# A change to a kernel

A Trainium2 kernel in Tile for eight cores. Each change is traced through the code before it is run; then its result is given, and at the end why.

## The inputs

From the reference program:

~~~python
D_MODEL = 1024
BATCH = 1
SEQ = 512
DEPTH = 1
N_MIXERS = 2
MEM_LEN = 256
D_FF = 2752
LN_EPS = 1e-5
ALPHA = (2 * DEPTH) ** 0.25
BETA_INIT = (8 * DEPTH) ** -0.25
GDN_HEADS = 6
GDN_DK = 128
GDN_DV = 128
GDN_W = GDN_HEADS * GDN_DV
GDN_CONV = 4
GDN_CHUNK = 64
DSA_HEADS = 12
DSA_DH = 64
DSA_W = DSA_HEADS * DSA_DH
DSA_KV_RANK = 256
IDX_HEADS = 8
IDX_DIM = 64
TOPK_MAX = 256
Q_BLOCK = 128
MEM_HEADS = 4
MEM_DH = 64
MEM_W = MEM_HEADS * MEM_DH
GDN_IN = 4 * GDN_W + 2 * GDN_HEADS + MEM_W
DSA_IN = DSA_W + DSA_KV_RANK + IDX_HEADS * IDX_DIM + IDX_DIM + IDX_HEADS + MEM_W
MIX_OUT = GDN_W + MEM_W
kernel_name = "hybrid_gdn_dsa_macaron_deepnorm"
~~~

The reference program's inputs, by name, type and shape, before any split over the cores:

~~~text
x: bfloat16 [1, 512, 1024]
mem: bfloat16 [1, 256, 1024]
l0_ffn1_w_in: bfloat16 [1024, 5504]
l0_ffn1_w_out: bfloat16 [2752, 1024]
l0_ln1_g: bfloat16 [1024]
l0_ln1_b: bfloat16 [1024]
l0_w_in: bfloat16 [1024, 3340]
l0_conv_w: bfloat16 [4, 2304]
l0_a_log: bfloat16 [6]
l0_dt_bias: bfloat16 [6]
l0_onorm_g: bfloat16 [128]
l0_w_mem_kv: bfloat16 [1024, 512]
l0_w_o: bfloat16 [1024, 1024]
l0_ln2_g: bfloat16 [1024]
l0_ln2_b: bfloat16 [1024]
l0_ffn2_w_in: bfloat16 [1024, 5504]
l0_ffn2_w_out: bfloat16 [2752, 1024]
l0_ln3_g: bfloat16 [1024]
l0_ln3_b: bfloat16 [1024]
l1_ffn1_w_in: bfloat16 [1024, 5504]
l1_ffn1_w_out: bfloat16 [2752, 1024]
l1_ln1_g: bfloat16 [1024]
l1_ln1_b: bfloat16 [1024]
l1_w_in: bfloat16 [1024, 1864]
l1_kv_norm_g: bfloat16 [256]
l1_w_uk: bfloat16 [12, 64, 256]
l1_w_uv: bfloat16 [12, 256, 64]
l1_kidx_ln_g: bfloat16 [64]
l1_kidx_ln_b: bfloat16 [64]
l1_w_mem_kv: bfloat16 [1024, 512]
l1_w_o: bfloat16 [1024, 1024]
l1_ln2_g: bfloat16 [1024]
l1_ln2_b: bfloat16 [1024]
l1_ffn2_w_in: bfloat16 [1024, 5504]
l1_ffn2_w_out: bfloat16 [2752, 1024]
l1_ln3_g: bfloat16 [1024]
l1_ln3_b: bfloat16 [1024]
~~~

## The kernel

This version passes the check below.

~~~python
import numpy as np
import ml_dtypes
from concourse import mybir, bass
ALPHA = 2.0 ** 0.25
G = [list(range(8))]
F32 = mybir.dt.float32
BF = mybir.dt.bfloat16
ACT = mybir.ActivationFunctionType
OP = mybir.AluOpType
AX = mybir.AxisListType
ET_ = mybir.EngineType
ALL = ("core_a", "core_b", "hbm")
FF = 344
KTS = [(0, 128), (128, 128), (256, 88)]
NLVL = 7
KORD = [(b, h) for b in range(4) for h in range(2)]
def input_shard_spec():
    return {
        "l0_ffn1_w_out": (ALL, None),
        "l0_ffn2_w_out": (ALL, None),
    }
def _consts():
    p = np.arange(128)
    ident = np.eye(128, dtype=np.float32)
    mask = (p[:, None] <= p[None, :]).astype(np.float32)
    lm = []
    for lv in range(NLVL):
        b = 1 << lv
        j, i = p[:, None], p[None, :]
        lm.append(((j // (2 * b) == i // (2 * b)) & ((j // b) % 2 == 0) & ((i // b) % 2 == 1)).astype(np.float32))
    sel = np.zeros((128, 4, 64), np.float32)
    for c in range(4):
        for r in range(8):
            for t in range(16):
                sel[r * 16 + t, c, c * 16 + t] = 0.5
    a_hi = np.float32(ml_dtypes.bfloat16(ALPHA))
    z128 = np.zeros((128, 128), np.float32)
    res = [z128, ident * a_hi, z128, ident * (ALPHA - a_hi), z128]
    cb = np.concatenate([ident, mask] + lm + [sel.reshape(128, 256), np.full((128, 128), 1 / 128), np.full((128, 128), 1 / 1024)] + res, axis=1).astype(ml_dtypes.bfloat16)
    same = (p[:, None] % 64) == (p[None, :] % 64)
    pm = np.where(same, 0.5, 0.0)
    cf = np.concatenate([mask, pm, np.ones((128, 128))], axis=1).astype(np.float32)
    return cb, cf
def kernel(tc, ins, outs):
    nc = tc.nc
    pid = nc.partition_id()
    head = pid % 6
    cb_np, cf_np = _consts()
    cb_d = nc.inline_tensor(cb_np, name="cbf")
    cf_d = nc.inline_tensor(cf_np, name="cff")
    with tc.sbuf_pool(name="w", bufs=1) as wp, tc.sbuf_pool(name="s", bufs=1) as sp, \
            tc.psum_pool(name="pa", bufs=8) as pa, \
            tc.manual_schedule(engines={ET_.PE, ET_.Activation, ET_.DVE}):
        def A(shape=(128, 512), dt=F32, name="a"):
            return pa.tile(list(shape), dt, name=name, tag="a")
        def B(shape=(128, 512), dt=F32, name="b"):
            return pa.tile(list(shape), dt, name=name, tag="a")
        mm = nc.tensor.matmul
        nc.scalar.preload_act_table(ACT.Silu)
        cb = wp.tile([128, cb_np.shape[1]], BF, name="cb")
        nc.sync.dma_start(out=cb[:, 0:128], in_=cb_d[:, 0:128])
        x_d = ins["x"][0]
        xs = [sp.tile([128, 1024], BF, name=f"xs{c}", tag=f"xs{c}") for c in range(4)]
        xv = x_d.rearrange("(s c t) d -> c s t d", s=8, c=4)
        for c in range(4):
            nc.sync.dma_start(out=xs[c][:], in_=xv[c])
        def load_wi(name, split):
            w = wp.tile([128, 8, 2 * FF], BF, name=name)
            src = ins[name].rearrange("(k p) f -> p k f", p=128)
            n = 8 // split
            for s in range(split):
                nc.sync.dma_start(out=w[:, s * n:(s + 1) * n, 0:FF], in_=src[:, s * n:(s + 1) * n, bass.ds(pid * FF, FF)])
                nc.sync.dma_start(out=w[:, s * n:(s + 1) * n, FF:2 * FF], in_=src[:, s * n:(s + 1) * n, bass.ds(pid * FF + 2752, FF)])
            return w
        def load_wo(name):
            w = wp.tile([128, 3, 1024], BF, name=name)
            nc.sync.dma_start(out=w[:, 0:2, :], in_=ins[name][0:256, :].rearrange("(k p) f -> p k f", p=128))
            nc.sync.dma_start(out=w[0:88, 2, :], in_=ins[name][256:344, :])
            return w
        wi1 = load_wi("l0_ffn1_w_in", 2)
        cw_s = sp.tile([12, 128], BF, name="cw_s")
        for j in range(4):
            nc.sync.dma_start(out=cw_s[j * 3:(j + 1) * 3, :], in_=ins["l0_conv_w"].rearrange("j (w f) -> j w f", w=3)[j, :, bass.ds(head * 128, 128)])
        wo1 = load_wo("l0_ffn1_w_out")
        nc.sync.dma_start(out=cb[:, 128:], in_=cb_d[:, 128:])
        cf = wp.tile([128, cf_np.shape[1]], F32, name="cf")
        nc.sync.dma_start(out=cf[:], in_=cf_d[:, :])
        idb = cb[:, 0:128]
        mask01 = cb[:, 128:256]
        lmask = [cb[:, 256 + 128 * l:384 + 128 * l] for l in range(NLVL)]
        so = 256 + 128 * NLVL
        sel = [cb[:, so + c * 64: so + (c + 1) * 64] for c in range(4)]
        o128, o1024 = cb[:, so + 256:so + 384], cb[:, so + 384:so + 512]
        ro = so + 512
        aI = [cb[:, ro + 128 + 256 * i:ro + 256 + 256 * i] for i in range(2)]
        aIw = [[cb[:, ro + 128 + 256 * i:ro + 384 + 256 * i], cb[:, ro + 256 * i:ro + 256 + 256 * i]] for i in range(2)]
        tri, pmm, ones_f = [cf[:, 128 * i:128 * (i + 1)] for i in range(3)]
        onesb = wp.tile([128, 1], BF, name="onesb")
        nc.gpsimd.memset(onesb[:], 1.0)
        eps5 = wp.tile([128, 1], F32, name="eps5")
        nc.gpsimd.memset(eps5[:], 1e-5)
        phalf = wp.tile([128, 4], F32, name="phalf")
        nc.gpsimd.memset(phalf[:], 0.5)
        epsq = wp.tile([128, 1], F32, name="epsq")
        nc.gpsimd.memset(epsq[:], 1e-6 * 128e-5)
        xres = sp.tile([128, 512], BF, name="xres")
        for h in range(2):
            nc.sync.dma_start(out=xres[h * 64:(h + 1) * 64, :], in_=x_d[bass.ds(pid * 64, 64), h * 512:(h + 1) * 512])
        def load_ln(i, hold):
            g = wp.tile([128, 2, 512], BF, name=f"ln{i}")
            for h in range(2):
                hold(g[h * 64:h * 64 + 1, 0, 0:1])
                hold(g[h * 64:h * 64 + 1, 1, 0:1])
            for j, nm in enumerate(("g", "b")):
                d = ins[f"l0_ln{i}_{nm}"]
                for h in range(2):
                    nc.sync.dma_start(out=g[h * 64:(h + 1) * 64, j, :], in_=d[h * 512:(h + 1) * 512].unsqueeze(0).to_broadcast([64, 512]))
            return g
        lnr_s = sp.tile([32, 128], BF, name="lnr_s")
        for i, nm in enumerate(("ln1_g", "ln1_b", "ln2_g", "ln2_b")):
            nc.sync.dma_start(out=lnr_s[i * 8:(i + 1) * 8, :], in_=ins["l0_" + nm].rearrange("(k p) -> k p", p=128))
        mem_s = sp.tile([128, 2, 1024], BF, name="mem_s")
        nc.sync.dma_start(out=mem_s[:], in_=ins["mem"][0].rearrange("(c p) d -> p c d", p=128))
        wkv = wp.tile([128, 8, 512], BF, name="wkv")
        nc.sync.dma_start(out=wkv[:], in_=ins["l0_w_mem_kv"].rearrange("(k p) f -> p k f", p=128))
        win = ins["l0_w_in"].rearrange("(k p) f -> p k f", p=128)
        wba = wp.tile([128, 8, 12], BF, name="wba")
        nc.sync.dma_start(out=wba[:], in_=win[:, :, 3072:3084])
        gp_b = sp.tile([128, 2, 6], BF, name="gp_b")
        nc.sync.dma_start(out=gp_b[:, 0, :], in_=ins["l0_a_log"][:].unsqueeze(0).to_broadcast([128, 6]))
        nc.sync.dma_start(out=gp_b[:, 1, :], in_=ins["l0_dt_bias"][:].unsqueeze(0).to_broadcast([128, 6]))
        wqm = wp.tile([128, 8, 256], BF, name="wqm")
        nc.sync.dma_start(out=wqm[:], in_=win[:, :, 3084:3340])
        wg = wp.tile([128, 4, 8, 128], BF, name="wg")
        def load_wg(m):
            nc.sync.dma_start(out=wg[:, m, :, :], in_=win[:, :, bass.ds(head * 128 + 768 * m, 128)])
        load_wg(1)
        load_wg(0)
        ong_b = sp.tile([128, 1], BF, name="ong_b")
        nc.sync.dma_start(out=ong_b[:], in_=ins["l0_onorm_g"][:].unsqueeze(1))
        xT = sp.tile([128, 8, 512], BF, name="xT")
        for c in range(4):
            t = B((128, 8, 128), BF, "xtp")
            for k in range(8):
                nc.tensor.transpose(out=t[:, k, :], in_=xs[c][:, k * 128:(k + 1) * 128], identity=idb)
            nc.vector.tensor_copy(xT[:, 0:4, c * 128:(c + 1) * 128], t[:, 0:4, :])
            nc.scalar.copy(xT[:, 4:8, c * 128:(c + 1) * 128], t[:, 4:8, :])
        def ffn_up(rhs, wi, nm):
            hT = sp.tile([128, 3, 512], BF, name=f"hT{nm}", tag="hT")
            ps = [[A(name="g"), A(name="u")] for _ in KTS]
            def m1(m, j, i):
                o, n = KTS[m]
                k, r = rhs[i]
                mm(ps[m][j][0:n, :], lhsT=wi[:, k, j * FF + o:j * FF + o + n], rhs=r, start=(i == 0), stop=(i == 7))
            for j in range(2):
                for i in range(4):
                    for m in range(3):
                        m1(m, j, i)
            for m in range(3):
                o, n = KTS[m]
                for j in range(2):
                    for i in range(4, 8):
                        m1(m, j, i)
                sg = sp.tile([128, 512], BF, name=f"sg{nm}{m}", tag=f"sg{m}")
                last = nc.scalar.activation(sg[0:n, :], ps[m][0][0:n, :], ACT.Silu)
                nc.vector.tensor_tensor(out=hT[0:n, m, :], in0=sg[0:n, :], in1=ps[m][1][0:n, :], op=OP.mult)
            return hT
        def ffn_down(hT, wo, nm, fill):
            ysend = [sp.tile([128, 4, 512], BF, name=f"ysend{nm}{j}", tag=f"ysend{j}") for j in range(2)]
            yrecv = [sp.tile([128, 4, 512], BF, name=f"yrecv{nm}{j}", tag=f"yrecv{j}") for j in range(2)]
            with tc.collective(replica_groups=G, shared_outs=[y[:] for y in yrecv], sems=2) as cc:
                incs = []
                for j in range(2):
                    for c in range(4):
                        y = A(name="y")
                        for kt, (o, n) in enumerate(KTS):
                            mm(y[:].rearrange("p (h f) -> p h f", h=2), lhsT=hT[0:n, kt, c * 128:(c + 1) * 128],
                               rhs=wo[0:n, kt, :].rearrange("p (h j f) -> p h j f", h=2, j=2)[:, :, j, :], start=(kt == 0), stop=(kt == 2))
                        if c % 2 == 0:
                            nc.vector.tensor_copy(ysend[j][:, c, :], y[:])
                        else:
                            nc.scalar.copy(ysend[j][:, c, :], y[:])
                    incs.append(cc.remote_dma_broadcast_einops(
                        yrecv[j][:].rearrange("p c f -> p (c f)"), ysend[j][:].rearrange("p c f -> p (c f)"),
                        remote_sem=cc.sems[j], rearrange="R (S t) f -> S (R t) f", sizes={"t": 16}))
                for j in range(2):
                    cc.wait_inc(cc.sems[j], incs[j], acquire=[yrecv[j][:]])
            return yrecv
        def residual_x():
            z = [A((128, 256), name=f"z{j}") for j in range(2)]
            for j in range(2):
                for i in range(2):
                    for h in range(2):
                        mm(z[j][h * 64:(h + 1) * 64, :], lhsT=aI[i][:, h * 64:(h + 1) * 64], rhs=xres[:, j * 256:(j + 1) * 256], start=(i == 0), stop=False)
            return z
        def residual_T(snd):
            z = [A((128, 256), name=f"z{j}") for j in range(2)]
            for j in range(2):
                for n, (i, b2) in enumerate([(i, b2) for i in range(2) for b2 in range(2)]):
                    for h in range(2):
                        mm(z[j][h * 64:(h + 1) * 64, :], lhsT=snd[j][:, b2, h, :], rhs=aIw[i][b2], start=(n == 0), stop=False)
            return z
        def sel_reduce(z, yrecv, j):
            for c in range(4):
                for h in range(2):
                    mm(z[j][h * 64:(h + 1) * 64, :], lhsT=sel[c], rhs=yrecv[j][:, c, h * 256:(h + 1) * 256], start=False, stop=(c == 3))
        def ln_stats(z, nm, between, after=None, pre=None):
            st = sp.tile([128, 2, 6], F32, name=f"st{nm}")
            for j in range(2):
                between(j)
                nc.vector.bn_stats(st[:, j, :], z[j][:])
            mv = sp.tile([128, 2], F32, name=f"mv{nm}")
            nc.vector.bn_aggr(mv[:], st[:])
            if pre:
                pre()
            pst = B((128, 2), F32, "pst")
            mm(pst[:], lhsT=pmm, rhs=mv[:], start=True, stop=True)
            if after:
                after()
            s = sp.tile([128, 6], F32, name=f"s{nm}")
            nc.vector.tensor_tensor(out=s[:, 1:2], in0=mv[:, 0:1], in1=pst[:, 0:1], op=OP.subtract)
            nc.vector.scalar_tensor_tensor(out=s[:, 2:3], in0=s[:, 1:2], scalar=s[:, 1:2], in1=pst[:, 1:2], op0=OP.mult, op1=OP.add)
            nc.scalar.activation(s[:, 3:4], s[:, 2:3], ACT.Ln, bias=eps5[:])
            nc.scalar.activation(s[:, 4:5], s[:, 3:4], ACT.Exp, scale=-0.5)
            nc.vector.tensor_copy(s[:, 0:1], pst[:, 0:1])
            return s
        def ln_gather(z, s, gT, nm, mid=None):
            zc = sp.tile([128, 256], F32, name=f"zc{nm}", tag="zc")
            nc.vector.tensor_scalar(out=zc[:], in0=z[1][:], scalar1=s[:, 0:1], scalar2=None, op0=OP.subtract)
            zn = sp.tile([128, 512], BF, name=f"zn{nm}", tag="zn")
            nc.vector.tensor_scalar(out=zn[:, 0:256], in0=z[0][:], scalar1=s[:, 0:1], scalar2=s[:, 4:5], op0=OP.subtract, op1=OP.mult)
            nc.scalar.mul(zn[:, 256:512], zc[:], s[:, 4:5])
            snd = [sp.tile([128, 2, 2, 64], BF, name=f"snd{nm}{i}") for i in range(2)]
            rcv = [sp.tile([128, 8, 256], BF, name=f"rcv{nm}{i}", tag=f"rcv{i}") for i in range(2)]
            if mid:
                mid()
            for i in range(2):
                tp = [B((128, 2, 64), BF, f"gtp{b2}") for b2 in range(2)]
                for b2 in range(2):
                    b = i * 2 + b2
                    nc.tensor.transpose(out=tp[b2][:].rearrange("p h t -> p (h t)"), in_=zn[:, b * 128:(b + 1) * 128], identity=idb)
                for h in range(2):
                    k0, k1 = h * 4 + i * 2, h * 4 + i * 2 + 1
                    nc.vector.tensor_scalar(out=snd[i][:, 0, h, :], in0=tp[0][:, h, :], scalar1=gT[:, 0, k0:k0 + 1], scalar2=gT[:, 1, k0:k0 + 1], op0=OP.mult, op1=OP.add)
                    nc.scalar.activation(snd[i][:, 1, h, :], tp[1][:, h, :], ACT.Identity, bias=gT[:, 1, k1:k1 + 1], scale=gT[:, 0, k1:k1 + 1])
            return snd, rcv
        def ln_center(z, s, ln, nm):
            t = sp.tile([128, 512], F32, name=f"lt{nm}", tag="lt")
            for j in range(2):
                sl = slice(j * 256, (j + 1) * 256)
                nc.vector.scalar_tensor_tensor(out=t[:, sl], in0=z[j][:], scalar=s[:, 0:1], in1=ln[:, 0, sl], op0=OP.subtract, op1=OP.mult)
            return t
        def warm(n):
            w = A(name="warm")
            for i in range(n):
                mm(w[:], lhsT=idb, rhs=cb[:, 256:768], start=True, stop=True)
        def bcast(cc, i, rcv, snd):
            return cc.remote_dma_broadcast_einops(rcv, snd, remote_sem=cc.sems[i], repeat="R p f -> S p R f")
        hT1 = ffn_up([(k, xT[:, k, :]) for k in range(8)], wi1, 1)
        cwp = B((128, 12), BF, "cwp")
        nc.tensor.transpose(out=cwp[:], in_=cw_s[:], identity=idb[0:12, 0:12])
        cw = sp.tile([128, 12], F32, name="cw")
        nc.vector.tensor_copy(cw[:], cwp[:])
        diag = wp.tile([128, 12, 128], BF, name="diag")
        for i in range(12):
            nc.gpsimd.tensor_scalar(out=diag[:, i, :], in0=idb, scalar1=cw[:, i:i + 1], scalar2=None, op0=OP.mult)
        P1 = [{l: sp.tile([128, 2, 128], BF, name=f"P{g}_{l}") for l in range(1, NLVL)} for g in range(2)]
        for g in range(2):
            for l in range(1, NLVL):
                nc.gpsimd.memset(P1[g][l][:], 0.0)
        qz = sp.tile([128, 2, 128], BF, name="qz")
        nc.gpsimd.memset(qz[:], 0.0)
        raw = [sp.tile([128, 515], BF, name=f"raw{m}") for m in range(3)]
        for m in range(3):
            nc.gpsimd.memset(raw[m][:, 0:3], 0.0)
        yr1 = ffn_down(hT1, wo1, 1, None)
        for m in (2, 3):
            nc.gpsimd.tensor_copy(wg[0:1, m, 0, 0:1], yr1[1][0:1, 0, 0:1])
            load_wg(m)
        nc.scalar.preload_act_table_set("natural_log_exp_and_others")
        lnp = B((128, 32), BF, "lnp")
        nc.tensor.transpose(out=lnp[:], in_=lnr_s[:], identity=idb[0:32, 0:32])
        lnT = sp.tile([128, 4, 8], F32, name="lnT")
        nc.vector.tensor_copy(lnT[:], lnp[:].rearrange("p (a k) -> p a k", a=4))
        negA = sp.tile([128, 6], F32, name="negA")
        nc.scalar.activation(negA[:], gp_b[:, 0, :], ACT.Exp)
        dtb = sp.tile([128, 6], F32, name="dtb")
        nc.vector.tensor_copy(dtb[:], gp_b[:, 1, :])
        nc.vector.tensor_scalar(out=negA[:], in0=negA[:], scalar1=-1.0, scalar2=None, op0=OP.mult)
        z1 = residual_x()
        memT = sp.tile([128, 8, 256], BF, name="memT")
        for k2 in range(4):
            t = B((128, 2, 2, 128), BF, "mtp")
            for kk in range(2):
                for c in range(2):
                    nc.tensor.transpose(out=t[:, kk, c, :], in_=mem_s[:, c, (k2 * 2 + kk) * 128:(k2 * 2 + kk + 1) * 128], identity=idb)
            if k2 % 2 == 0:
                nc.scalar.copy(memT[:, k2 * 2:k2 * 2 + 2, :], t[:].rearrange("p a c t -> p a (c t)"))
            else:
                nc.vector.tensor_copy(memT[:, k2 * 2:k2 * 2 + 2, :], t[:].rearrange("p a c t -> p a (c t)"))
        KT = sp.tile([128, 2, 256], BF, name="KT")
        Vm = sp.tile([128, 2, 256], BF, name="Vm")
        pk = A((128, 2, 256), F32, "pk")
        pkv = {}
        def mem_k(m, ks):
            for k in ks:
                mm(pk[:, m, :], lhsT=wkv[:, k, m * 128:(m + 1) * 128], rhs=memT[:, k, :], start=(k == 0), stop=(k == 7))
        def mem_v(mt, ks):
            if ks[0] == 0:
                pkv[mt] = A((128, 256), F32, "pv")
            for k in ks:
                mm(pkv[mt][:], lhsT=memT[:, k, mt * 128:(mt + 1) * 128], rhs=wkv[:, k, 256:512], start=(k == 0), stop=(k == 7))
            if ks[-1] == 7:
                nc.scalar.copy(Vm[:, mt, :], pkv[mt][:])
        LO, HI = range(4), range(4, 8)
        def after1():
            mem_k(0, HI)
            mem_k(1, LO)
        s1 = ln_stats(z1, 1, lambda j: sel_reduce(z1, yr1, j), after=after1, pre=lambda: mem_k(0, LO))
        snd1, rcv1 = ln_gather(z1, s1, lnT[:, 0:2, :], 1)
        mem_k(1, HI)
        mem_v(0, LO)
        nc.scalar.mul(KT[:], pk[:], 0.125)
        grc = sp.tile([128, 8, 12], F32, name="grc")
        gsn = sp.tile([128, 2, 6], F32, name="gsn")
        with tc.collective(replica_groups=G, shared_outs=[r[:] for r in rcv1] + [grc[:]], sems=3) as cc:
            incs = [bcast(cc, i, rcv1[i][:], snd1[i][:].rearrange("p a h t -> p (a h t)")) for i in range(2)]
            pba = B((128, 2, 6), F32, "pba")
            for i, (b, h) in enumerate(KORD):
                for d in range(2):
                    mm(pba[d * 64:(d + 1) * 64, :, :].rearrange("p a s -> p (a s)"), lhsT=snd1[b // 2][:, b % 2, h, :], rhs=wba[:, h * 4 + b, :], start=(i == 0), stop=(i == 7))
            gt = sp.tile([128, 5, 6], F32, name="gt")
            eb, zz, nz, ez, lz = [gt[:, i, :] for i in range(5)]
            nc.scalar.activation(eb, pba[:, 0, :], ACT.Exp, scale=-1.0)
            nc.vector.tensor_tensor(out=zz, in0=pba[:, 1, :], in1=dtb[:], op=OP.add)
            nc.vector.scalar_tensor_tensor(out=nz, in0=zz, scalar=-1.0, in1=zz, op0=OP.mult, op1=OP.min)
            nc.scalar.activation(ez, nz, ACT.Exp)
            nc.scalar.activation(lz, ez, ACT.Ln, bias=1.0)
            nc.scalar.preload_act_table(ACT.Tanh)
            nc.vector.tensor_scalar(out=eb, in0=eb, scalar1=1.0, scalar2=None, op0=OP.add)
            nc.vector.reciprocal(eb, eb)
            nc.vector.tensor_scalar(out=gsn[:, 0, :], in0=eb, scalar1=-1.0, scalar2=None, op0=OP.mult)
            nc.vector.scalar_tensor_tensor(out=lz, in0=zz, scalar=0.0, in1=lz, op0=OP.max, op1=OP.add)
            nc.vector.tensor_tensor(out=gsn[:, 1, :], in0=lz, in1=negA[:], op=OP.mult)
            incs.append(bcast(cc, 2, grc[:], gsn[:].rearrange("p a s -> p (a s)")))
            for i, r in enumerate((rcv1[0], rcv1[1], grc)):
                cc.wait_inc(cc.sems[i], incs[i], acquire=[r[:]])
        pq = B((128, 2, 64), F32, "pq")
        for m in range(2):
            for i, (b, h) in enumerate(KORD):
                mm(pq[:, m, :], lhsT=wqm[:, h * 4 + b, m * 128:(m + 1) * 128], rhs=snd1[b // 2][:, b % 2, h, :], start=(i == 0), stop=(i == 7))
        for hh in range(2):
            nc.vector.tensor_copy(qz[hh * 64:(hh + 1) * 64, :, hh * 64:(hh + 1) * 64], pq[hh * 64:(hh + 1) * 64, :, :])
        mem_v(0, HI)
        psc = A((128, 2, 256), F32, "psc")
        for m in range(2):
            mm(psc[:, m, :], lhsT=qz[:, m, :], rhs=KT[:, m, :], start=True, stop=True)
        nmx = sp.tile([128, 2], F32, name="nmx")
        nc.vector.tensor_reduce(out=nmx[:], in_=psc[:], axis=AX.X, op=OP.max, negate=True)
        pe_ = sp.tile([128, 2, 256], BF, name="pe_")
        sm = sp.tile([128, 4], F32, name="sm")
        for m in range(2):
            nc.scalar.activation(pe_[:, m, :], psc[:, m, :], ACT.Exp, bias=nmx[:, m:m + 1], accum_out=sm[:, m:m + 1])
        nc.vector.reciprocal(sm[:, 2:4], sm[:, 0:2])
        for m in range(2):
            nc.gpsimd.tensor_scalar(out=pe_[:, m, :], in0=pe_[:, m, :], scalar1=sm[:, 2 + m:3 + m], scalar2=None, op0=OP.mult)
        def proj_start(m):
            p = A(name="proj")
            def step(a, n):
                for i in range(a, a + n):
                    b, h = KORD[i]
                    o = ((b % 2) * 2 + h) * 64
                    mm(p[:], lhsT=wg[:, m, h * 4 + b, :], rhs=rcv1[b // 2][:, :, o:o + 64], start=(i == 0), stop=(i == 7))
            return p, step
        sil = [sp.tile([128, 512], BF, name=f"sil{m}") for m in range(3)]
        th = [sp.tile([128, 512], F32, name=f"th{m}", tag=f"xs{m}") for m in range(4)]
        qT, kT, vT = sil
        H = lambda t, g: t[:, g * 256:(g + 1) * 256]
        C = lambda t, c: t[:, c * 128:(c + 1) * 128]
        def raw_copy(m, p, g, eng):
            o = raw[m][:, 3 + g * 256:3 + (g + 1) * 256]
            if eng == "a":
                nc.scalar.copy(o, H(p, g))
            else:
                nc.vector.tensor_copy(o, H(p, g))
        def conv_mm(m, pc, a, n, js=range(4)):
            for j in js:
                mm(pc[:, a:a + n], lhsT=diag[:, j * 3 + m, :], rhs=raw[m][:, j + a:j + a + n], start=(j == 0), stop=(j == 3))
        def silu2(m, pc, a, n):
            nc.scalar.activation(th[m][:, a:a + n], pc[:, a:a + n], ACT.Tanh, scale=0.5)
            nc.vector.scalar_tensor_tensor(out=sil[m][:, a:a + n], in0=th[m][:, a:a + n], scalar=1.0, in1=pc[:, a:a + n], op0=OP.add, op1=OP.mult)
        pk_, stepk = proj_start(1)
        stepk(0, 8)
        raw_copy(1, pk_, 0, "a")
        gsel = sp.tile([128, 2, 4], F32, name="gsel")
        gv = grc[:].rearrange("p (c two) (w s) -> p two w c s", two=2, w=2)
        for hf in range(2):
            nc.vector.tensor_copy(gsel[hf * 64:(hf + 1) * 64].unsqueeze(3), gv[hf * 64:(hf + 1) * 64, hf, :, :, bass.ds(head, 1)])
        raw_copy(1, pk_, 1, "d")
        nbeta, graw = gsel[:, 0, :], gsel[:, 1, :]
        wo_t = wp.tile([128, 8, 1024], BF, name="wo_t")
        wi2 = wp.tile([128, 8, 2 * FF], BF, name="wi2")
        wo2 = wp.tile([128, 3, 1024], BF, name="wo2")
        def hold(ap):
            nc.gpsimd.tensor_copy(ap, rcv1[1][0:1, 0, 0:1])
        hold(wo_t[0:1, 0, 0:1])
        nc.sync.dma_start(out=wo_t[:], in_=ins["l0_w_o"].rearrange("(k p) f -> p k f", p=128))
        hold(wi2[0:1, 0, 0:1])
        hold(wi2[0:1, 0, FF:FF + 1])
        src = ins["l0_ffn2_w_in"].rearrange("(k p) f -> p k f", p=128)
        nc.sync.dma_start(out=wi2[:, :, 0:FF], in_=src[:, :, bass.ds(pid * FF, FF)])
        nc.sync.dma_start(out=wi2[:, :, FF:2 * FF], in_=src[:, :, bass.ds(pid * FF + 2752, FF)])
        hold(wo2[0:1, 0, 0:1])
        hold(wo2[0:1, 2, 0:1])
        nc.sync.dma_start(out=wo2[:, 0:2, :], in_=ins["l0_ffn2_w_out"][0:256, :].rearrange("(k p) f -> p k f", p=128))
        nc.sync.dma_start(out=wo2[0:88, 2, :], in_=ins["l0_ffn2_w_out"][256:344, :])
        ln3 = load_ln(3, hold)
        sq = sp.tile([128, 512], BF, name="sq")
        cols = sp.tile([128, 5, 4], F32, name="cols")
        ss, rs_, w_c, wn, v_c = [cols[:, i, :] for i in range(5)]
        gx = sp.tile([128, 3, 4], F32, name="gx")
        eg = sp.tile([128, 3, 4], F32, name="eg")
        ET = sp.tile([128, 4, 128], F32, name="ET")
        NT = sp.tile([128, 4, 128], BF, name="NT")
        NTm = [sp.tile([128, 4, 128], BF, name=f"NTm{l}") for l in range(NLVL)]
        mb2 = lambda l: lmask[l].unsqueeze(1).to_broadcast([128, 2, 128])
        idb2 = idb.unsqueeze(1).to_broadcast([128, 2, 128])
        Z = [sp.tile([128, 2, 128], BF, name=f"Z{g}") for g in range(2)]
        X = [sp.tile([128, 2, 128], BF, name=f"X{g}") for g in range(2)]
        pA_ = [None, None]
        pss = [None, None]
        pcK = [None, None]
        pq_, stepq = proj_start(0)
        pv_, stepv = proj_start(2)
        def vcopy(o, i):
            nc.vector.tensor_copy(o, i)
        def acopy(o, i):
            nc.scalar.copy(o, i)
        def x0(g):
            p = A((128, 2, 128), F32, "pX0")
            for i in range(2):
                mm(p[:, i, :], lhsT=Z[g][:, i, :], rhs=idb, start=True, stop=True)
            (acopy if g == 0 else vcopy)(X[g][:], p[:])
        def conv_k(g):
            pcK[g] = A((128, 256), name=f"pcK{g}")
            for j in range(4):
                mm(pcK[g][:], lhsT=diag[:, j * 3 + 1, :], rhs=raw[1][:, j + g * 256:j + g * 256 + 256], start=(j == 0), stop=(j == 3))
        def silk(g):
            nc.scalar.activation(H(th[1], g), pcK[g][:], ACT.Tanh, scale=0.5)
            nc.vector.scalar_tensor_tensor(out=H(kT, g), in0=H(th[1], g), scalar=1.0, in1=pcK[g][:], op0=OP.add, op1=OP.mult)
            nc.scalar.activation(H(sq, g), H(kT, g), ACT.Square)
        def kk(g):
            pA_[g] = A((128, 2, 128), F32, "pA_")
            pss[g] = B((128, 2), F32, "pss")
            for i in range(2):
                mm(pA_[g][:, i, :], lhsT=C(kT, 2 * g + i), rhs=C(kT, 2 * g + i), start=True, stop=True)
            for i in range(2):
                mm(pss[g][:, i:i + 1], lhsT=C(sq, 2 * g + i), rhs=onesb[:], start=True, stop=True)
        def et_sub(g):
            for c in (2 * g, 2 * g + 1):
                nc.vector.tensor_scalar(out=ET[:, c, :], in0=pR[:, c, :], scalar1=gx[:, 0, c:c + 1], scalar2=0.0, op0=OP.subtract, op1=OP.min)
            nc.scalar.activation(ET[:, 2 * g:2 * g + 2], ET[:, 2 * g:2 * g + 2], ACT.Exp)
        def wcols(g):
            cs = slice(2 * g, 2 * g + 2)
            nc.vector.tensor_scalar(out=ss[:, cs], in0=pss[g][:], scalar1=4e-6, scalar2=None, op0=OP.add)
            nc.vector.reciprocal(rs_[:, cs], ss[:, cs])
            nc.vector.tensor_tensor(out=wn[:, cs], in0=nbeta[:, cs], in1=rs_[:, cs], op=OP.mult)
        def nt(g):
            cs = slice(2 * g, 2 * g + 2)
            for i in range(2):
                c = 2 * g + i
                nc.vector.scalar_tensor_tensor(out=NT[:, c, :], in0=pA_[g][:, i, :], scalar=wn[:, c:c + 1], in1=ET[:, c, :], op0=OP.mult, op1=OP.mult)
            for l in (0, 1):
                nc.vector.tensor_tensor(out=NTm[l][:, cs], in0=NT[:, cs], in1=mb2(l), op=OP.mult)
                if l == 0:
                    nc.vector.tensor_tensor(out=Z[g][:], in0=NTm[0][:, cs], in1=idb2, op=OP.add)
        stepq(0, 2)
        conv_k(0)
        conv_k(1)
        pg = B((128, 8), F32, "pg")
        mm(pg[:, 0:4], lhsT=tri, rhs=graw, start=True, stop=True)
        mm(pg[:, 4:8], lhsT=ones_f, rhs=graw, start=True, stop=True)
        pR = A((128, 4, 128), F32, "pR")
        r_mm = lambda c: mm(pR[:, c, :], lhsT=graw[:, c:c + 1].to_broadcast([128, 128]), rhs=tri, start=True, stop=True)
        for c in range(4):
            r_mm(c)
        silk(0)
        nc.vector.tensor_copy(gx[:, 0:3:2, :], pg[:].rearrange("p (a c) -> p a c", a=2))
        kk(0)
        stepq(2, 2)
        silk(1)
        et_sub(0)
        wcols(0)
        et_sub(1)
        nc.vector.tensor_tensor(out=gx[:, 1, :], in0=gx[:, 2, :], in1=gx[:, 0, :], op=OP.subtract)
        nt(0)
        kk(1)
        stepq(4, 4)
        nc.scalar.copy(raw[0][:, 3:259], H(pq_, 0))
        nc.scalar.copy(raw[0][:, 259:515], H(pq_, 1))
        stepv(0, 2)
        nc.scalar.activation(eg[:], gx[:], ACT.Exp)
        eR = sp.tile([128, 4, 128], F32, name="eR")
        nc.scalar.activation(eR[:], pR[:], ACT.Exp)
        x0(0)
        nc.scalar.preload_act_table(ACT.Silu)
        wcols(1)
        nt(1)
        stepv(2, 6)
        x0(1)
        for l in range(2, NLVL):
            for g in range(2):
                cs = slice(2 * g, 2 * g + 2)
                nc.gpsimd.tensor_tensor(out=NTm[l][:, cs], in0=NT[:, cs], in1=mb2(l), op=OP.mult)
        nc.gpsimd.tensor_scalar(out=w_c, in0=wn, scalar1=-1.0, scalar2=None, op0=OP.mult)
        nc.gpsimd.tensor_tensor(out=v_c, in0=ss, in1=phalf[:], op=OP.pow)
        ETm = sp.tile([128, 4, 128], F32, name="ETm")
        qdT = sp.tile([128, 512], BF, name="qdT")
        sqq = sp.tile([128, 512], BF, name="sqq")
        QKT = sp.tile([128, 4, 128], BF, name="QKT")
        RHS = sp.tile([128, 4, 256], BF, name="RHS")
        Kd = sp.tile([128, 4, 128], BF, name="Kd")
        Gt = sp.tile([128, 512], F32, name="Gt")
        ong = sp.tile([128, 1], F32, name="ong")
        nc.gpsimd.tensor_copy(ong[:], ong_b[:])
        kt_s = sp.tile([128, 4, 128], BF, name="kt_s")
        omT = sp.tile([128, 2, 64], BF, name="omT")
        pT = sp.tile([128, 2, 2, 128], BF, name="pT")
        T = {}
        def work():
            p = pv_
            pc = [A((128, 256), name=f"pcQ{g}") for g in range(2)]
            for g in range(2):
                for j in range(4):
                    mm(pc[g][:], lhsT=diag[:, j * 3, :], rhs=raw[0][:, j + g * 256:j + g * 256 + 256], start=(j == 0), stop=(j == 3))
                nc.scalar.activation(H(qT, g), pc[g][:], ACT.Silu)
                nc.scalar.copy(raw[2][:, 3 + g * 256:259 + g * 256], H(p, g))
                yield
            pgt, sg_ = proj_start(3)
            sg_(0, 2); yield
            sg_(2, 2); yield
            nc.gpsimd.tensor_tensor(out=qdT[:], in0=qT[:], in1=eR[:].rearrange("p c t -> p (c t)"), op=OP.mult)
            sg_(4, 2); yield
            sg_(6, 2)
            nc.gpsimd.tensor_tensor(out=ETm[:], in0=ET[:], in1=mask01.unsqueeze(1).to_broadcast([128, 4, 128]), op=OP.mult)
            yield
            pc = [A((128, 256), name=f"pcV{g}") for g in range(2)]
            for g in range(2):
                for j in range(4):
                    mm(pc[g][:], lhsT=diag[:, j * 3 + 2, :], rhs=raw[2][:, j + g * 256:j + g * 256 + 256], start=(j == 0), stop=(j == 3))
                nc.scalar.activation(H(vT, g), pc[g][:], ACT.Silu)
                yield
            ktp = B((128, 4, 128), BF, "ktp")
            for c in range(4):
                nc.tensor.transpose(out=ktp[:, c, :], in_=C(kT, c), identity=idb)
            nc.vector.tensor_copy(kt_s[:], ktp[:])
            bc = lambda i: eg[:, i, :].unsqueeze(2).to_broadcast([128, 4, 128])
            nc.gpsimd.tensor_tensor(out=RHS[:, :, 128:256], in0=kt_s[:], in1=bc(0), op=OP.mult)
            nc.gpsimd.tensor_tensor(out=Kd[:], in0=kt_s[:], in1=bc(1), op=OP.mult)
            yield
            nc.scalar.activation(Gt[:], pgt[:], ACT.Silu)
            vtp = [B((128, 2, 128), BF, f"vtp{g}") for g in range(2)]
            for c in range(4):
                nc.tensor.transpose(out=vtp[c // 2][:, c % 2, :], in_=C(vT, c), identity=idb)
            yield
            for c in range(4):
                if c < 2:
                    nc.scalar.mul(RHS[:, c, 0:128], vtp[c // 2][:, c % 2, :], v_c[:, c:c + 1])
                else:
                    nc.vector.tensor_scalar(out=RHS[:, c, 0:128], in0=vtp[c // 2][:, c % 2, :], scalar1=v_c[:, c:c + 1], scalar2=None, op0=OP.mult)
                if c == 1:
                    yield
            yield
            pQ = A((128, 4, 128), F32, "pQ")
            for c in range(4):
                mm(pQ[:, c, :], lhsT=C(kT, c), rhs=C(qT, c), start=True, stop=True)
            yield
            nc.vector.tensor_tensor(out=QKT[:], in0=pQ[:], in1=ETm[:], op=OP.mult)
            nc.scalar.activation(sqq[:], qT[:], ACT.Square, scale=1.31072 ** 0.5)
            yield
            ppt = B((128, 2, 2, 128), BF, "ppt")
            for m in range(2):
                for mt in range(2):
                    nc.tensor.transpose(out=ppt[:, m, mt, :], in_=pe_[:, m, mt * 128:(mt + 1) * 128], identity=idb)
            nc.vector.tensor_copy(pT[:], ppt[:])
            yield
        wk = work()
        fill = lambda n=1: [next(wk, None) for _ in range(n)]
        def cols_of(t, l, odd):
            return t.rearrange("p i (n two b) -> p i n two b", two=2, b=1 << l)[:, :, :, odd, :]
        def cview(t, l):
            return t.rearrange("p i (n b) -> p i n b", b=1 << l)
        def p_step(g, l):
            p = cview(A((128, 2, 64), F32, "pP")[:], l)
            xe = cols_of(X[g][:], l, 0)
            for i in range(2):
                mm(p[:, i], lhsT=NTm[l][:, 2 * g + i, :], rhs=xe[:, i], start=True, stop=True)
            (acopy if g == 0 else vcopy)(cols_of(P1[g][l][:], l, 0), p)
        def y_step(g, l):
            pe1 = cols_of(P1[g][l][:], l, 0)
            if l < NLVL - 1:
                xe = cols_of(X[g][:], l, 0)
                p = cview(A((128, 2, 64), F32, "pX")[:], l)
                for i in range(2):
                    mm(p[:, i], lhsT=idb, rhs=xe[:, i], start=True, stop=False)
                    mm(p[:, i], lhsT=Z[g][:, i, :], rhs=pe1[:, i], start=False, stop=True)
                acopy(xe, p)
            zo = cols_of(Z[g][:], l, 1)
            p = cview(A((128, 2, 64), F32, "pZ")[:], l)
            for i in range(2):
                mm(p[:, i], lhsT=P1[g][l][:, i, :], rhs=zo[:, i], start=True, stop=True)
            nc.vector.tensor_tensor(out=zo, in0=p, in1=zo, op=OP.add)
        p_step(0, 1)
        fill()
        for l in range(1, NLVL):
            y_step(0, l)
            fill()
            p_step(1, l)
            fill()
            if l < NLVL - 1:
                p_step(0, l + 1)
                fill()
            y_step(1, l)
            fill()
        for _ in wk:
            pass
        nc.scalar.preload_act_table_set("natural_log_exp_and_others")
        UW = sp.tile([128, 4, 256], BF, name="UW")
        U = lambda c: UW[:, c, 0:128]
        W = lambda c: UW[:, c, 128:256]
        MT = sp.tile([128, 2, 128], BF, name="MT")
        PT = sp.tile([128, 4, 128], BF, name="PT")
        S = [None] + [sp.tile([128, 128], BF, name=f"S{c}") for c in (1, 2, 3)]
        pU = [None] * 4
        def u_mm(c):
            pU[c] = A((128, 256), F32, "pU")
            mm(pU[c][:], lhsT=Z[c // 2][:, c % 2, :], rhs=RHS[:, c, :], start=True, stop=True)
        def u_ev(c):
            if c % 2 == 0:
                nc.vector.tensor_scalar(out=UW[:, c, :], in0=pU[c][:], scalar1=w_c[:, c:c + 1], scalar2=None, op0=OP.mult)
            else:
                nc.scalar.mul(UW[:, c, :], pU[c][:], w_c[:, c:c + 1])
        def s_mm(c):
            p = A((128, 128), F32, "pS")
            mm(p[:], lhsT=Kd[:, c, :], rhs=U(c), start=True, stop=(c == 0))
            if c > 0:
                mm(p[:], lhsT=MT[:, c - 1, :], rhs=S[c][:], start=False, stop=True)
            nc.scalar.copy(S[c + 1][:], p[:])
        def m_mm(c):
            p = A((128, 128), F32, "pM")
            mm(p[:], lhsT=W(c), rhs=Kd[:, c, :], start=True, stop=True)
            nc.vector.scalar_tensor_tensor(out=MT[:, c - 1, :], in0=idb, scalar=eg[:, 2, c:c + 1], in1=p[:], op0=OP.mult, op1=OP.subtract)
        def p_mm(c):
            p = A((128, 128), F32, "pPT")
            mm(p[:], lhsT=W(c), rhs=QKT[:, c, :], start=True, stop=True)
            nc.vector.tensor_tensor(out=PT[:, c, :], in0=C(qdT, c), in1=p[:], op=OP.subtract)
        osq = sp.tile([128, 512], BF, name="osq")
        ob_ = sp.tile([128, 512], F32, name="ob_", tag="xs0")
        rs2 = sp.tile([128, 512], F32, name="rs2", tag="xs1")
        osend = sp.tile([128, 512], BF, name="osend")
        def o_mm(p, i, c):
            mm(p[:, i, :], lhsT=U(c), rhs=QKT[:, c, :], start=True, stop=(c == 0))
            if c > 0:
                mm(p[:, i, :], lhsT=S[c][:], rhs=PT[:, c, :], start=False, stop=True)
        def rms_a(p, sl):
            p = p[:].rearrange("p c t -> p (c t)")
            nc.scalar.activation(osq[:, sl], p, ACT.Square)
            nc.vector.scalar_tensor_tensor(out=ob_[:, sl], in0=p, scalar=ong[:], in1=Gt[:, sl], op0=OP.mult, op1=OP.mult)
        def rms_b(sl):
            p = A((128, sl.stop - sl.start), F32, "pms")
            mm(p[:], lhsT=o1024, rhs=sqq[:, sl], start=True, stop=False)
            mm(p[:], lhsT=o128, rhs=osq[:, sl], start=False, stop=True)
            nc.scalar.activation(rs2[:, sl], p[:], ACT.Ln, bias=epsq[:])
            nc.scalar.activation(rs2[:, sl], rs2[:, sl], ACT.Exp, scale=-0.5)
            nc.vector.tensor_tensor(out=osend[:, sl], in0=ob_[:, sl], in1=rs2[:, sl], op=OP.mult)
        u_mm(0); u_mm(1)
        u_ev(0); u_ev(1)
        u_mm(2); u_mm(3)
        u_ev(2); u_ev(3)
        s_mm(0)
        m_mm(1); p_mm(1)
        pOa = A((128, 2, 128), F32, "pOa")
        pOb = A((128, 1, 128), F32, "pOb")
        pOc = A((128, 1, 128), F32, "pOc")
        o_mm(pOa, 0, 0)
        m_mm(2)
        s_mm(1)
        o_mm(pOa, 1, 1)
        p_mm(2); p_mm(3)
        s_mm(2)
        rms_a(pOa, slice(0, 256))
        o_mm(pOb, 0, 2)
        o_mm(pOc, 0, 3)
        rms_a(pOc, slice(384, 512))
        rms_a(pOb, slice(256, 384))
        rms_b(slice(0, 256))
        rms_b(slice(256, 512))
        mem_v(1, range(8))
        warm(2)
        po = B((128, 2, 128), F32, "po")
        for m in range(2):
            for mt in range(2):
                mm(po[:, m, :], lhsT=Vm[:, mt, m * 128:(m + 1) * 128], rhs=pT[:, m, mt, :], start=(mt == 0), stop=(mt == 1))
        for hh in range(2):
            nc.vector.tensor_copy(omT[hh * 64:(hh + 1) * 64, :, :], po[hh * 64:(hh + 1) * 64, :, hh * 64:(hh + 1) * 64])
        orecv = sp.tile([128, 8, 64], BF, name="orecv")
        with tc.collective(replica_groups=G, shared_outs=[orecv[:]], sems=1) as cc:
            inc = cc.remote_dma_broadcast_einops(orecv[:], osend[:], remote_sem=cc.sems[0], rearrange="R p (S t) -> S p R t")
            cc.wait_inc(cc.sems[0], inc, acquire=[orecv[:]])
        z2 = residual_T(snd1)
        def w_o(j, kts):
            for kt in kts:
                l = omT[:, kt - 6, :] if kt >= 6 else orecv[:, kt, :]
                for h in range(2):
                    mm(z2[j][h * 64:(h + 1) * 64, :], lhsT=l, rhs=wo_t[:, kt, h * 512 + j * 256:h * 512 + (j + 1) * 256], start=False, stop=(kt == 5))
        w_o(0, (6, 7))
        w_o(1, (6, 7))
        s2 = ln_stats(z2, 2, lambda j: w_o(j, range(6)))
        snd2, rcv2 = ln_gather(z2, s2, lnT[:, 2:4, :], 2)
        nc.scalar.preload_act_table(ACT.Silu)
        with tc.collective(replica_groups=G, shared_outs=[r[:] for r in rcv2], sems=2) as cc:
            incs = [bcast(cc, i, rcv2[i][:], snd2[i][:].rearrange("p a h t -> p (a h t)")) for i in range(2)]
            for i in range(2):
                cc.wait_inc(cc.sems[i], incs[i], acquire=[rcv2[i][:]])
        warm(8)
        rhs2 = []
        for b, h in KORD:
            o = ((b % 2) * 2 + h) * 64
            rhs2.append((h * 4 + b, rcv2[b // 2][:, :, o:o + 64].rearrange("p r (c t) -> p c r t", c=4)))
        hT2 = ffn_up(rhs2, wi2, 2)
        yr2 = ffn_down(hT2, wo2, 2, None)
        nc.scalar.preload_act_table_set("natural_log_exp_and_others")
        z3 = residual_T(snd2)
        s3 = ln_stats(z3, 3, between=lambda j: sel_reduce(z3, yr2, j))
        tf = ln_center(z3, s3, ln3, 3)
        x3b = sp.tile([128, 512], BF, name="x3b")
        fin = [sp.tile([128, 8, 256], BF, name=f"fin{j}", tag=f"rcv{j}") for j in range(2)]
        with tc.collective(replica_groups=G, shared_outs=[f[:] for f in fin], sems=2) as cc:
            incs = []
            for j in range(2):
                sl = slice(j * 256, (j + 1) * 256)
                nc.vector.scalar_tensor_tensor(out=x3b[:, sl], in0=tf[:, sl], scalar=s3[:, 4:5], in1=ln3[:, 1, sl], op0=OP.mult, op1=OP.add)
                incs.append(bcast(cc, j, fin[j][:], x3b[:, sl]))
            for j in range(2):
                cc.wait_inc(cc.sems[j], incs[j], acquire=[fin[j][:]])
        ov = outs[0][0].rearrange("(r q) (h j f) -> j h q r f", r=8, h=2, j=2)
        for j in range(2):
            for h in range(2):
                nc.sync.dma_start(out=ov[j, h], in_=fin[j][h * 64:(h + 1) * 64, :, :])
~~~

## The check

Each version is built for the chip and then run in the instruction-level simulator with its race detector on. The run must end, and the outputs must be finite and agree with the reference within bounds. A version can fail by a data race, a semaphore race, a deadlock, NaN or inf, wrong values, a read of memory that it has not written, or a refusal by the build. The simulator fills memory that was never written with NaN and refuses most reads of bytes that still belong to an earlier tile. Tile gives a tile its slot at its first write; tiles of one tag take their slots in the order in which the code first writes them, while other ready work may be reordered; a deadlock over slots is found when the kernel is built. The race detector takes semaphore waits and drains, with what follows from them, as order. Queue order serves between TensorE's matmuls and transposes, except in the row-tile case below; on another engine it does not order a compute instruction's write after an earlier compute instruction's read, whatever the distance. It also counts as data races, when nothing orders them, two engines on one PSUM bank and 32-partition quadrant, reads included; two matmuls from different row tiles of one tiling mode into one bank and quadrant; and two Pool instructions in which different Q7 cores both read or both write the same 16 partitions, the cores being counted from each operand's start partition. A wait on an engine's compute instruction covers its earlier compute instructions. Most reads of SBUF or PSUM bytes last written under another tensor's name are refused, padding included.

## Change 1, to the kernel above

~~~diff
--- before.py
+++ after.py
@@ -1,6 +1,8 @@
 import numpy as np
 import ml_dtypes
 from concourse import mybir, bass
+from concourse.libnrt import PhysicalAddress, get_dma_mask_from_physical, logical_to_physical_core_id
+from concourse.kernels.custom_comms.operand import DstId, remote_transfer
 ALPHA = 2.0 ** 0.25
 G = [list(range(8))]
 F32 = mybir.dt.float32
@@ -13,6 +15,7 @@
 FF = 344
 KTS = [(0, 128), (128, 128), (256, 88)]
 NLVL = 7
+NENG = 8
 KORD = [(b, h) for b in range(4) for h in range(2)]
 def input_shard_spec():
     return {
@@ -244,12 +247,6 @@
                     nc.vector.tensor_scalar(out=snd[i][:, 0, h, :], in0=tp[0][:, h, :], scalar1=gT[:, 0, k0:k0 + 1], scalar2=gT[:, 1, k0:k0 + 1], op0=OP.mult, op1=OP.add)
                     nc.scalar.activation(snd[i][:, 1, h, :], tp[1][:, h, :], ACT.Identity, bias=gT[:, 1, k1:k1 + 1], scale=gT[:, 0, k1:k1 + 1])
             return snd, rcv
-        def ln_center(z, s, ln, nm):
-            t = sp.tile([128, 512], F32, name=f"lt{nm}", tag="lt")
-            for j in range(2):
-                sl = slice(j * 256, (j + 1) * 256)
-                nc.vector.scalar_tensor_tensor(out=t[:, sl], in0=z[j][:], scalar=s[:, 0:1], in1=ln[:, 0, sl], op0=OP.subtract, op1=OP.mult)
-            return t
         def warm(n):
             w = A(name="warm")
             for i in range(n):
@@ -732,17 +729,29 @@
         nc.scalar.preload_act_table_set("natural_log_exp_and_others")
         z3 = residual_T(snd2)
         s3 = ln_stats(z3, 3, between=lambda j: sel_reduce(z3, yr2, j))
-        tf = ln_center(z3, s3, ln3, 3)
-        x3b = sp.tile([128, 512], BF, name="x3b")
+        tf = sp.tile([128, 512], F32, name="tf")
+        x3b = [sp.tile([128, 256], BF, name=f"x3b{j}") for j in range(2)]
+        for j in range(2):
+            sl = slice(j * 256, (j + 1) * 256)
+            nc.vector.scalar_tensor_tensor(out=tf[:, sl], in0=z3[j][:], scalar=s3[:, 0:1], in1=ln3[:, 0, sl], op0=OP.subtract, op1=OP.mult)
+            nc.vector.scalar_tensor_tensor(out=x3b[j][:], in0=tf[:, sl], scalar=s3[:, 4:5], in1=ln3[:, 1, sl], op0=OP.mult, op1=OP.add)
         fin = [sp.tile([128, 8, 256], BF, name=f"fin{j}", tag=f"rcv{j}") for j in range(2)]
         with tc.collective(replica_groups=G, shared_outs=[f[:] for f in fin], sems=2) as cc:
-            incs = []
-            for j in range(2):
-                sl = slice(j * 256, (j + 1) * 256)
-                nc.vector.scalar_tensor_tensor(out=x3b[:, sl], in0=tf[:, sl], scalar=s3[:, 4:5], in1=ln3[:, 1, sl], op0=OP.mult, op1=OP.add)
-                incs.append(bcast(cc, j, fin[j][:], x3b[:, sl]))
-            for j in range(2):
-                cc.wait_inc(cc.sems[j], incs[j], acquire=[fin[j][:]])
+            for arm in tc.SwitchCoreId([ET_.Pool], n=512):
+                rank = arm.logical % 8
+                dst = logical_to_physical_core_id(arm.logical - rank, arm.node_id_4, trn_type="TRN2")
+                pa_ = PhysicalAddress.from_phys(dst, node_id=arm.node_id_4)
+                free = get_dma_mask_from_physical(arm.pa.phys, dst)
+                engines = [e for e in range(16) if free >> e & 1]
+                assert len(engines) >= NENG, (arm, free)
+                mask = sum(1 << e for e in engines[:NENG])
+                for j in range(2):
+                    cc.remote_dma_fused([remote_transfer(
+                        dst_ids=[DstId(rid=pa_.rid, pnc=pa_.pnc)], dma_engine_mask=mask,
+                        remote_sem=cc.sems[j].sem, src=x3b[j][:], dst=fin[j][:, rank, :])])
+                if rank == 0:
+                    for j in range(2):
+                        cc.wait_inc(cc.sems[j], 8 * NENG, acquire=[fin[j][:]])
         ov = outs[0][0].rearrange("(r q) (h j f) -> j h q r f", r=8, h=2, j=2)
         for j in range(2):
             for h in range(2):
~~~

### Trace

1. Hunks in order.
- Imports add `PhysicalAddress`, `get_dma_mask_from_physical`, `logical_to_physical_core_id`, `DstId`, `remote_transfer`.
- A constant `NENG = 8` is added.
- `ln_center` is removed, and with it its tile `lt3` of tag "lt", [128, 512] F32.
- The tail gets `tf` [128, 512] F32, and `x3b` becomes two [128, 256] BF tiles. The centring and scaling pairs are interleaved per `j` and moved ahead of the collective.
- The collective body changes from two `bcast` calls and two waits to a Pool switch over core ids. It issues two fused transfers per arm into `fin[j][:, rank, :]` and has waits of `8 * NENG` only under `if rank == 0`.
- The output DMAs `nc.sync.dma_start(out=ov[j, h], in_=fin[j][...])` are unchanged.

2. Names and the removed function. Is `ln_center` called elsewhere? Its only call was `tf = ln_center(z3, s3, ln3, 3)`, which is replaced. Does `pa_` clobber something? The PSUM pool is `pa` and the list is `pA_`, so these are three different names. `mask`, `free`, `engines` and `rank` are read nowhere after the block. `src` is only a keyword here. No shadowing harms a later line.

3. Space. Removed: `lt` at 2048 bytes per partition and `x3b` at 1024. Added: `tf` at 2048 and two tiles at 512 each, 1024 together. The sum is unchanged, so no space refusal arises from the change.

4. Vector arithmetic. For `j` = 0, `sl` is 0:256. The first instruction reads `z3[0]` in PSUM, the scalar `s3[:, 0:1]` and `ln3[:, 0, 0:256]` in SBUF, and writes `tf[:, 0:256]`. It has one PSUM tensor input, which VectorE allows. The second reads `tf[:, 0:256]`, `s3[:, 4:5]` and `ln3[:, 1, 0:256]`, and writes `x3b[0]`. For `j` = 1 the columns are 256:512 with `z3[1]` and `x3b[1]`. Is the VectorE read after write of `tf` left unordered? Both accesses name the tile `tf`, so Tile tracks the dependency and emits its semaphore. `s3[:, 4:5]` comes from the ScalarE Exp in `ln_stats`, tracked likewise. The values are the same as before: (z − mean)·g·rstd + b. All operands start at partition 0, so the quadrants agree.

5. Sender side, by hand. `rank = arm.logical % 8`.
- First arm, logical 0: rank 0, destination logical 0 − 0 = 0.
- Middle arm, logical 4: rank 4, destination logical 4 − 4 = 0.
- Last core of the group, logical 7: rank 7, destination 7 − 7 = 0.

Every core therefore addresses exactly one destination, the group's rank 0. `dst_ids=[DstId(rid=pa_.rid, pnc=pa_.pnc)]` is a list of length one. For rank 4 and `j` = 0 the transfer moves [128, 256] BF into `fin[0][:, 4, :]`, 512 bytes per partition. The slices for ranks 0 to 7 are disjoint in rank 0's tile, so writers do not overlap there.

6. Count on rank 0. Do the increments reach 64? Eight senders each use `NENG` = 8 engines, chosen by the mask. If each engine posts one increment on the remote semaphore, 8 × 8 = 64 = `8 * NENG`. The Trainium skill describes each participating engine posting a +1 after its data for ordinary DMAs. It does not say what the fused remote transfer adds, and the body of `remote_dma_fused` is not printed. Nothing printed shows the count to be wrong. The two semaphores are separate for the two `j`, so the transfers of one cannot fill the other's wait. On rank 0, `fin` is fully written and waited for before the output DMAs.

7. Source lifetime and readiness. `x3b[j]` is not written again, so a slow send cannot read a later value. `fin[j]` has tag `rcv{j}`, the slot of `rcv2[j]`, which the second FFN read as its moving operand. Could a sender overwrite it early? `shared_outs=[f[:] for f in fin]` still names both tiles to the collective, as does `acquire` on rank 0. The readiness exchange itself is not printed. No contradiction is visible.

8. Receiver side on ranks 1 to 7. Who writes `fin` there? The former `bcast` used `repeat="R p f -> S p R f"`, which delivered every core's block to every core. Now the only write to `fin` is `dst=fin[j][:, rank, :]`, and by step 5 its destination is rank 0 for every arm. Take rank 4: it sends its two blocks away, the line `if rank == 0:` is false, and no wait is issued. Nothing writes its own `fin[0]` or `fin[1]`, not even its own block 4, because that too goes to rank 0's memory.

9. What rank 4 then does. The two loops over `j` and `h` after the collective stand outside any arm. So rank 4 issues four output DMAs reading `fin[0][0:64]`, `fin[0][64:128]`, `fin[1][0:64]` and `fin[1][64:128]`, each [64, 8, 256]. The bytes in that slot were last written as `rcv2[0]` and `rcv2[1]` by the second layer norm's gather, under another tensor's name. The check refuses such a read. Does the declaration in `shared_outs` or the `acquire` in the rank 0 arm make the bytes valid? These can make Tile order the DMAs, but they move no data into ranks 1 to 7. If no refusal came, the output on rank 4 would hold normalised activations of layer norm 2 in transposed layout, finite but wrong.

10. Is there a restriction of the output to rank 0? No printed line puts the output DMAs under a rank condition. Whether only core 0's output is compared is not printed, but the read itself happens on all eight cores whatever is compared.

11. Does anything stop earlier? The non-root cores wait on nothing that lacks an increment, so there is no hang there. Rank 0's wait rests on 64, which step 6 finds consistent. The engine assertion needs eight free engines in the mask. The helper that returns the mask is not printed, and this stays open. A refusal at build is possible but not shown.

12. Weighing. The certain defect on the printed lines is that seven cores read `fin`, which no instruction or peer fills on them, over bytes left by `rcv2`. It occurs on every schedule. Second is wrong values on those cores if the stale read were tolerated. Third is an unseen builder refusal or a different increment count. The forecast is that the run is expected to stop with a refused read in the output DMAs of a non-root core. A pass remains possible only if the fill of those cores is neither policed nor compared.

Verdict before the run: it reads memory that it has not written, or goes out of bounds (chance of passing: 27 in 100).

### Result

The version read memory that it had not written, or went out of bounds.

~~~text
concourse.bass_interp.WorkerFailure: Worker process crashed during simulation: 2 (exit code 1), 3 (exit code 1), 4 (exit code 1), 5 (exit code 1), 6 (exit code 1), 7 (exit code 1), 8 (exit code 1)
Worker 2 raised RuntimeError: Attempt to read data for sbuf tensor fin0_1359 (id: 148) accessed memory that's potentially conflicting with
- rcv20_1156 (line 237, id: 132)
(The other workers' errors are in this exception's `raised`, and on stderr.)
~~~

## Trying a fix

Steps 8 and 9 found this fault. `fin0_1359` is `fin[0]` in the slot of `rcv20_1156`, which is `rcv2[0]`; only worker 2's error is printed, and seven workers, 2 to 8, match ranks 1 to 7. This repair keeps the output DMAs on the filled core.

~~~diff
--- before.py
+++ after.py
@@ -753,6 +753,6 @@
                     for j in range(2):
                         cc.wait_inc(cc.sems[j], 8 * NENG, acquire=[fin[j][:]])
-        ov = outs[0][0].rearrange("(r q) (h j f) -> j h q r f", r=8, h=2, j=2)
-        for j in range(2):
-            for h in range(2):
-                nc.sync.dma_start(out=ov[j, h], in_=fin[j][h * 64:(h + 1) * 64, :, :])
+                    ov = outs[0][0].rearrange("(r q) (h j f) -> j h q r f", r=8, h=2, j=2)
+                    for j in range(2):
+                        for h in range(2):
+                            nc.gpsimd.dma_start(out=ov[j, h], in_=fin[j][h * 64:(h + 1) * 64, :, :])
~~~

Only the rank 0 arm now reads `fin`, after both announced counts of 64, and its DMAs are issued from Pool, the engine that the switch names. Ranks 1 to 7 read nothing stale. The space is unchanged. The remaining risks are a comparison of every core's output, since seven cores now write none, a builder that refuses a plain DMA inside an arm of the collective, and an increment count other than 64. The first weighs most. Chance of passing: 62 in 100.

The patched version passed the check.

The run confirms that the read is gone and that 64 counts per `j` arrive on rank 0; it was not run on a chip. The patch cures the fault by keeping the read where the data lands. It gives up the sync queue for the output DMAs and any output on ranks 1 to 7, which the pass suggests are not compared. A second switch on SP after the join is another place to mend, untested.

## Why change 1 failed

The rule comes from the check's text: most reads of SBUF or PSUM bytes last written under another tensor's name are refused, and this one was. Before the change, `bcast` delivered every block to every core and each core's output DMAs waited for it, so the slot shared through `rcv{j}` held `fin` bytes everywhere. On a chip (not run) the failing version would leave old `rcv2` bytes in the outputs of ranks 1 to 7, while core 0's is complete.

The trace in hindsight. The forecast was right, and by the true cause. Steps 5, 8 and 9 decided it. One phrase of step 8, "no wait is issued", holds only inside the arm. A dependent after the join waits for the largest announced total, and the join pads the other cores' semaphores up to it; so those output DMAs do wait, but no data came. The pass bears out step 6's 8 × 8 = 64 and settles step 11's doubt over eight free engines, since the patched version keeps both. The second fault named, wrong output on ranks 1 to 7, becomes no output there.

To carry over. When a broadcast to all cores is replaced by a gather to one, check on each remaining core who writes the receive tile before every read of it that this core still makes, inside the per-core arms or after them.
